# A change to a kernel

A Trainium2 kernel in raw Bass. Each change is traced through the code before it is run; then its result is given, and at the end why.

## The inputs

From the reference program:

~~~python
D_MODEL = 1024
BATCH = 1
SEQ = 512
DEPTH = 2
MEM_LEN = 256
BRANCH_WIDTH = D_MODEL // 2
N_BRANCH = 4
RWKV_HEAD_DIM = 64
RWKV_HEADS = BRANCH_WIDTH // RWKV_HEAD_DIM
RWKV_LORA = 64
RWKV_GN_EPS = 64e-5
MLA_NOPE = 64
MLA_ROPE = 32
MLA_V = 64
MLA_HEADS = BRANCH_WIDTH // MLA_V
MLA_Q_LORA = 3 * D_MODEL // 8
MLA_KV_LORA = D_MODEL // 4
ROPE_THETA = 10000.0
Q_BLOCK = 128
CONV_KERNEL = 31
XATTN_HEADS = 4
XATTN_HEAD_DIM = BRANCH_WIDTH // XATTN_HEADS
DEEPNORM_ALPHA = (2.0 * DEPTH) ** 0.25
DEEPNORM_BETA = (8.0 * DEPTH) ** -0.25
LN_EPS = 1e-5
RMS_EPS = 1e-6
MASK_VALUE = -1e30
RWKV_SHIFT_COLS = 3 * BRANCH_WIDTH + 2 * RWKV_LORA
SPLIT_SIZES = (
    RWKV_SHIFT_COLS, BRANCH_WIDTH,
    MLA_Q_LORA, MLA_KV_LORA, MLA_ROPE, BRANCH_WIDTH,
    2 * BRANCH_WIDTH, BRANCH_WIDTH,
    BRANCH_WIDTH, BRANCH_WIDTH,
    N_BRANCH * D_MODEL,
)
SPLIT_POINTS = tuple(int(s) for s in np.cumsum(SPLIT_SIZES)[:-1])
IN_COLS = int(sum(SPLIT_SIZES))
GRID_W = 64
def setup_inputs(seed=0):
    out = dict(first_inputs(seed))
    for name, value in second_inputs(seed + 1).items():
        if name != "x":
            out[name + "_2"] = value
    return out
def setup_inputs(seed=0):
    import zlib
    import numpy as np
    out = dict(_drawn_inputs(seed))
    spreads = {}
    factors = {'mem': 6.332,
     'b_gate': 8.0,
     'rwkv_w2': 8.0,
     'rwkv_a0': 8.0,
     'rwkv_a2': 2.762,
     'rwkv_k_k': 8.0,
     'rwkv_k_a': 8.0,
     'rwkv_lnx_g': 8.0,
     'rwkv_lnx_b': 8.0,
     'mla_q_norm': 8.0,
     'mla_w_uq': 5.014,
     'mla_kv_norm': 8.0,
     'mla_w_ukv': 3.745,
     'conv_b': 8.0,
     'conv_ln_g': 8.0,
     'conv_ln_b': 8.0,
     'xattn_w_mem_kv': 6.093,
     'ctx_2': 2.781,
     'b_ada_2': 2.886,
     'g_mix_2': 5.601,
     'g_ffn_2': 3.141,
     'q_gain_2': 8.0,
     'k_gain_2': 8.0,
     'pool_scale_2': 6.845}
    for name, (base, spread) in spreads.items():
        noise = np.random.default_rng([zlib.crc32(name.encode()), seed]).standard_normal(out[name].shape)
        drawn = base * np.exp(spread * noise) if base else spread * noise
        out[name] = __import__('jax').numpy.asarray(drawn.astype(out[name].dtype))
    for name, factor in factors.items():
        out[name] = (out[name] * factor).astype(out[name].dtype)
    return out
~~~

## The kernel

This version passes the check below. Parts that the changes do not touch are left out, as marked.

~~~python
from contextlib import ExitStack
import numpy as np
import concourse.bass as bass
from concourse import mybir
from concourse.alu_op_type import AluOpType as ALU
F32 = mybir.dt.float32
I32 = mybir.dt.int32
F32R = mybir.dt.float32r
ACT = mybir.ActivationFunctionType
AX_X = mybir.AxisListType.X
P = 128
T = 512
D = 1024
DK = D // P
W = 512
WT = W // P
NB = 4
LAYERS = 2
MEM = 256
CTX = 256
# ... lines 21 to 33 left out
for _name, _n in (("b_gate", 32), ("mu", 13), ("w0", 4), ("a0", 4), ("k_k", 4), ("k_a", 4), ("r_k", 4),
                  ("lnx_g", 4), ("lnx_b", 4), ("q_norm", 3), ("kv_norm", 2), ("conv_b", 4),
                  ("cln_g", 4), ("cln_b", 4), ("ln_g", 8), ("ln_b", 8), ("conv_w", WT * TAPS),
# ... lines 37 to 42 left out
for _name, _n in (("ident", 128), ("head_ones", 128), ("ones", 128), ("tri", 128), ("m0", 64),
                  ("lev", 6 * 64), ("eye", 64), ("causal", 128), ("swap", 32), ("freq", 1), ("sign", 1),
# ... lines 45 to 48 left out
STAGE_CHUNKS = (("rwkv", RW_TILES), ("mla", 6 + 3 + 2), ("conv", 8), ("xattn", 4 + 8), ("gates", 16),
                ("merge", 6 * 8), ("out", 8))
FIRST = {}
_at = 0
for _name, _n in STAGE_CHUNKS:
    FIRST[_name] = _at
# ... lines 55 to 61 stand in the diff
    def __call__(self, name):
        if name not in self.of:
            self.of[name] = self.handles[len(self.of)]
        return self.of[name]
class Stream:
    def __init__(self, W, source, is_split):
        self.ring, self.highs, self.lows, self.arrived, self.used, self.hi_made, self.lo_made = W
        self.source, self.splits = source, is_split
        self.sent = self.hi_at = self.lo_at = 0
    def send(self, sp, upto):
        for n in range(self.sent, upto):
            last = n - RING
            if last in self.splits:
                sp.wait_ge(self.lo_made, self.splits.index(last) + 1)
            elif last >= 0:
                sp.wait_ge(self.used, last + 1)
            sp.dma_start(self.ring[:, n % RING, :], self.source(n)).then_inc(self.arrived[n % RING], 16)
        self.sent = max(self.sent, upto)
    def hi(self, nc, act, upto):
        for n in range(self.hi_at, upto):
            if n in self.splits:
                s = self.splits.index(n)
                self.wait(act, n)
                if s >= PARTS:
                    act.wait_ge(self.used, self.splits[s - PARTS] + 1)
                nc.scalar.activation(self.high(n), self.chunk(n), ACT.Copy).then_inc(self.hi_made, 1)
        self.hi_at = max(self.hi_at, upto)
    def lo(self, nc, pool, upto):
        for n in range(self.lo_at, upto):
            if n in self.splits:
                pool.wait_ge(self.hi_made, self.splits.index(n) + 1)
                nc.gpsimd.tensor_tensor(self.low(n), self.chunk(n), self.high(n).bitcast(F32), ALU.subtract).then_inc(self.lo_made, 1)
        self.lo_at = max(self.lo_at, upto)
    def wait(self, eng, n):
        eng.wait_ge(self.arrived[n % RING], 16 * (n // RING + 1))
    def wait_high(self, pe, n):
        pe.wait_ge(self.hi_made, self.splits.index(n) + 1)
    def wait_split(self, pe, n):
        pe.wait_ge(self.lo_made, self.splits.index(n) + 1)
    def chunk(self, n):
        return self.ring[:, n % RING, :]
    def high(self, n):
        return self.highs[:, self.splits.index(n) % PARTS, :]
    def low(self, n):
        return self.lows[:, self.splits.index(n) % PARTS, :]
def with_high(nc, ps, high, xhigh, xlow, start, mark=None):
    mm = nc.tensor.matmul(ps, high, xhigh, start=start, stop=False)
    if mark is not None:
        mm.then_inc(mark, 1)
    nc.tensor.matmul(ps, high, xlow, start=False, stop=False)
def three(nc, ps, high, low, xhigh, xlow, start, stop, mark=None):
    mm = nc.tensor.matmul(ps, high, xhigh, start=start, stop=False)
    if mark is not None:
        mm.then_inc(mark, 1)
    nc.tensor.matmul(ps, high, xlow, start=False, stop=False)
    return nc.tensor.matmul(ps, low, xhigh, start=False, stop=stop)
def tile_of(chunk, k, m=P):
    return chunk[:, k * m:(k + 1) * m]
def build(nc, A):
    with ExitStack() as ctx:
        def sb(name, shape, dt=F32):
            return ctx.enter_context(nc.sbuf_tensor(name, shape, dt))
        pools = [[nc.alloc_semaphore(f"stage{p}_{i}") for i in range(50)] for p in range(2)]
        arrived = [nc.alloc_semaphore(f"chunk_arrived{i}") for i in range(RING)]
        used = nc.alloc_semaphore("chunks_used")
# ... lines 127 to 130 left out
        PS = ctx.enter_context(nc.psum_tensor("ps", [P, 8, 512], F32))
        turn = [0]
        def stage():
            turn[0] += 1
            return Names(pools[turn[0] % 2]), pools[(turn[0] + 1) % 2]
        WR = (sb("ring", [P, RING, CW]), sb("highs", [P, PARTS, CW], F32R), sb("lows", [P, PARTS, CW], F32R),
              arrived, used, hi_made, lo_made)
        mods = sb("mods", [P, LAYERS, 96])
        XH, XL = sb("x_high", [P, DK, T], F32R)[:, :, :], sb("x_low", [P, DK, T], F32R)[:, :, :]
        with ExitStack() as one:
            first(nc, one, A, PS, XH, XL, WR, mods, stage, loaded)
        with ExitStack() as two:
            second(nc, two, A, PS, XH, XL, WR, mods, stage, constants, stored)
def clear(sp, sems):
    for s in sems:
        sp.sem_clear(s)
class Pair:
    def __init__(self, query, key, value, nkeys, out, group, diagonal=None):
        self.query, self.key, self.value = query, key, value
        self.nkeys, self.out, self.group, self.diagonal = nkeys, out, group, diagonal
# ... lines 151 to 157 stand in the diff
    lead = 1 if wide else 2
    stats = small.rearrange("p (s u) -> p s u", s=4)
    first_batch, by_act, by_dve = [0], [0], [0]
    for p in pairs:
        first_batch.append(first_batch[-1] + len(p.batches))
# ... lines 163 to 165 left out
    for i, p in enumerate(pairs):
        half = len(p.batches) // 2
        copied += [("turned_act", by_act[i] + b + 1) for b in range(half)] + [("turned_dve", by_dve[i] + b + 1) for b in range(half)]
    ends = {p.group: i for i, p in enumerate(pairs)}
    def scores(i, u):
        n = pairs[i].nkeys
# ... lines 172 to 174 left out
    def prob(i, u):
        return probs[i % 3][:, u * pairs[i].nkeys:(u + 1) * pairs[i].nkeys]
# ... lines 177 to 181 left out
    with nc.Block() as block:
# ... lines 183 to 186 left out
        def _(pe):
            def make_scores(i):
                p = pairs[i]
                if i >= lead:
                    pe.wait_ge(S("probs"), 2 * (i - lead + 1))
# ... lines 192 to 208 left out
            def product(i):
# ... lines 210 to 212 left out
                if p.group >= 2:
                    pe.wait_ge(S("out"), p.group - 1)
# ... lines 215 to 218 left out
                mm.then_inc(S("product"), 1)
# ... lines 220 to 231 left out
        def _(act):
            def exponent(i):
                for u in range(2):
# ... lines 235 to 238 left out
                    nc.scalar.activation(prob(i, u), scores(i, u), ACT.Exp, scale=scale, bias=stats[:, 1, n:n + 1], accum_out=stats[:, 2, n:n + 1]).then_inc(S("probs"), 1)
            def turned_out(i):
                p = pairs[i]
                if i >= 2:
                    act.wait_ge(S("product"), i - 1)
                for b in range(len(p.batches) // 2):
                    u, kb, n = p.batches[b]
                    act.wait_ge(S("turned"), first_batch[i] + b + 1)
                    nc.scalar.activation(turned_prob(i, u, kb, n), PS[:, bank(i, b), 0:n * P], ACT.Copy).then_inc(S("turned_act"), 1)
            def finish(g):
                act.wait_ge(S("product"), ends[g] + 1)
                dst, view = results[g]
                nc.scalar.activation(dst, view(PS[:, 6 + g % 2, :]), ACT.Copy).then_inc(S("out"), 1)
            exponent(0)
            for i in range(N + 2):
                if not wide and i + 1 < N:
                    exponent(i + 1)
                if 1 <= i <= N:
# ... lines 257 to 266 stand in the diff
                    n = 2 * i + u
                    nc.gpsimd.tensor_scalar(prob(i, u), prob(i, u), stats[:, 3, n:n + 1], None, ALU.mult).then_inc(S("normed"), 1)
        @block.vector
        def _(dve):
            v = nc.vector
            def maximum(i):
                p = pairs[i]
                dve.wait_ge(S("scores"), i + 1)
                if p.diagonal is not None:
                    for u in range(2):
                        s = scores(i, u)[:, p.diagonal:p.diagonal + P]
                        v.tensor_tensor(s, s, causal, ALU.add).then_inc(S("causal"), 1)
                for u in range(2):
                    n = 2 * i + u
                    if p.diagonal is not None:
                        dve.wait_ge(S("causal"), n + 1)
                    v.tensor_reduce(stats[:, 0, n:n + 1], scores(i, u), AX_X, ALU.max).then_inc(S("max"), 1)
                    dve.wait_ge(S("max"), n + 1)
                    v.tensor_scalar(stats[:, 1, n:n + 1], stats[:, 0, n:n + 1], -scale, None, ALU.mult).then_inc(S("negmax"), 1)
            def invert(i):
                dve.wait_ge(S("probs"), 2 * i + 2)
                v.reciprocal(stats[:, 3, 2 * i:2 * i + 2], stats[:, 2, 2 * i:2 * i + 2]).then_inc(S("inverse"), 1)
            def turned_out(i):
                p = pairs[i]
                half = len(p.batches) // 2
                if i >= 2:
                    dve.wait_ge(S("product"), i - 1)
                for b in range(half, 2 * half):
# ... lines 295 to 310 stand in the diff
    xh = XH.bitcast(F32)
    used = WR[4]
    cst = sb("cst", [P, NCST])
    par = sb("par", [P, NPAR])
# ... lines 315 to 322 stand in the diff
    def par_col(name, k=0):
        a = PCOL[name] + k
        return par[:, a:a + 1]
    def XT(i, n=1, w=T):
        return X[:, i * T:(i + n) * T] if n == 1 else X[:, i * T:i * T + n * w].rearrange("p (n t) -> p n t", n=n)
    ident = C("ident", P)
    S, other = stage()
    with nc.Block() as block:
        @block.sync
        def _(sp):
            for k in range(0, DK, 2):
                sp.dma_start(X[:, (4 + k) * T:(6 + k) * T], A["xT"][:, k * T:(k + 2) * T]).then_inc(S(f"x_in{k}"), 16)
                if k == 0:
                    sp.dma_start(cst[:, :], A["cst1"]).then_inc(loaded, 16)
                    sp.dma_start(X[64:96, 0:T].bitcast(I32), A["pos"].partition_broadcast(32)).then_inc(loaded, 16)
# ... lines 338 to 373 left out
        def _(act):
            for k in range(DK):
                act.wait_ge(S(f"x_in{k // 2 * 2}"), 16)
                nc.scalar.activation(XH[:, k, :], XT(4 + k), ACT.Copy).then_inc(S("x_hi"), 1)
            act.wait_ge(S("angles"), 1)
            nc.scalar.activation(rope[64:96, 0, :], X[64:96, 3 * T:4 * T], ACT.Sin).then_inc(S("sines"), 1)
            nc.scalar.activation(rope[64:96, 1, :], X[64:96, T:2 * T], ACT.Sin).then_inc(S("sines"), 1)
        @block.gpsimd
        def _(pool):
            for k in range(DK):
                pool.wait_ge(S("x_hi"), k + 1)
                nc.gpsimd.tensor_tensor(XL[:, k, :], XT(4 + k), xh[:, k, :], ALU.subtract).then_inc(S("x_lo"), 1)
    with nc.Fori(0, LAYERS) as layer:
        stream = Stream(WR, lambda n: A["w1"][bass.ds(layer, 1), n, :, :].rearrange("l p c -> p (l c)"), SPLIT1)
        def gemm(pe, bank, n, rhs, done, m=P, base=0, wait_bank=None):
            stream.wait(pe, n)
            for k in range(DK):
                mm = nc.tensor.matmul(PS[base:base + m, bank, 0:rhs.shape[2]], tile_of(stream.chunk(n), k)[:, 0:m],
                                      rhs[:, k, :], start=(k == 0), stop=(k == DK - 1))
                if k == 0 and n:
                    mm.then_inc(used, 1)
            mm.then_inc(done, 1)
        def gemm3(pe, bank, n, xh, xl, done):
            stream.wait_high(pe, n)
            for k in range(DK):
                with_high(nc, PS[:, bank, :], tile_of(stream.high(n), k), xh[:, k, :], xl[:, k, :], k == 0, used if k == 0 and n else None)
            stream.wait_split(pe, n)
            for k in range(DK):
                mm = nc.tensor.matmul(PS[:, bank, :], tile_of(stream.low(n), k), xh[:, k, :], start=False, stop=(k == DK - 1))
            mm.then_inc(done, 1)
        n0 = FIRST["rwkv"]
# ... lines 405 to 414 left out
        S, other = stage()
# ... lines 416 to 637 left out
        S, other = stage()
# ... lines 639 to 856 left out
        n0 = FIRST["mla"]
        QL, QN = XT(4, 5), XT(9, 5)
        SQ, KP, RST = XT(14, 5), XT(19), XT(20, 2)
# ... lines 860 to 862 left out
        S, other = stage()
# ... lines 864 to 887 left out
                    mm = nc.tensor.matmul(PS[:, bank, :], C("ones", P), SQ[:, t, :], start=t in (0, 3), stop=t in (2, 4))
# ... lines 889 to 1023 left out
        n0, nx, ng = FIRST["conv"], FIRST["xattn"], FIRST["gates"]
        H0 = X[:, 0:4 * (T + TAPS - 1)].rearrange("p (c t) -> p c t", c=4)
        SGM, ACC, Y0, SQ, RST = XT(5, 4), XT(9, 4), XT(13, 4), XT(17, 4), XT(21)
        QX, KX, VX = XT(22, 4), X[:, 26 * T:28 * T].rearrange("p (h t) -> p h t", h=4), XT(28, 2)
        memT = XT(44, 8, MEM)
        GNOW, GLATER = XT(30, 4), XT(34, 8)
        S, other = stage()
        with nc.Block() as block:
# ... lines 1032 to 1071 left out
                    mm = nc.tensor.matmul(PS[:, 0, :], C("ones", P), ACC[:, c, :], start=(c == 0), stop=(c == 3))
# ... lines 1073 to 1075 left out
                    mm = nc.tensor.matmul(PS[:, 1, :], C("ones", P), SQ[:, c, :], start=(c == 0), stop=(c == 3))
                mm.then_inc(S("sumsq"), 1)
            @block.scalar
            def _(act):
                a = nc.scalar
                stream.hi(nc, act, n0 + 7)
                for c in range(4):
                    act.wait_ge(S("u"), 4 + c + 1)
                    a.activation(SGM[:, c, :], PS[:, 4 + c, :], ACT.Sigmoid).then_inc(S("gate"), 1)
                    stream.hi(nc, act, n0 + 8 + c)
                for t in range(10):
# ... lines 1087 to 1090 left out
                    act.wait_ge(S("product"), t + 1)
                    dst, src = ((QX[:, t, :], PS[:, 4 + t % 4, :]) if t < 4 else (KX[:, t - 4, :], PS[:, 4 + t % 4, 0:MEM]) if t < 8
                                else (VX[:, t - 8, :], PS[:, 4 + t - 8, :]))
                    a.activation(dst, src, ACT.Copy).then_inc(S("evicted"), 1)
                stream.hi(nc, act, ng + 2)
                for t in range(16):
                    act.wait_ge(S("gate_product"), t + 1)
                    if 4 <= t < 8:
                        act.wait_ge(S("gated"), t - 3)
                    a.activation(GNOW[:, t % 4, :] if t < 8 else GLATER[:, t - 8, :], PS[:, 4 + t % 4, :], ACT.Silu).then_inc(S("silu"), 1)
                    stream.hi(nc, act, ng + min(t + 3, 16 + 1))
                for c in range(4):
                    act.wait_ge(S("centred"), c + 1)
                    a.activation(SQ[:, c, :], Y0[:, c, :], ACT.Square).then_inc(S("sq"), 1)
                act.wait_ge(S("sumsq"), 1)
                a.activation(RST, PS[:, 1, :], ACT.Ln, scale=1.0 / W, bias=C("eps", 1, 2)).then_inc(S("log"), 1)
                act.wait_ge(S("log"), 1)
                a.activation(RST, RST, ACT.Exp, scale=-0.5).then_inc(S("rstd"), 1)
                for c in range(4):
                    act.wait_ge(S("normed"), c + 1)
                    a.activation(BR[:, 8 + c, :], Y0[:, c, :], ACT.Silu, scale=par_col("cln_g", c), bias=par_col("cln_b", c)).then_inc(S("branch"), 1)
            @block.vector
            def _(dve):
                v = nc.vector
                v.memset(H0[:, :, 0:TAPS - 1], 0.0).then_inc(S("pad"), 1)
                for c in range(4):
                    dve.wait_ge(S("gate"), c + 1)
# ... lines 1118 to 1120 left out
                for tap in range(TAPS):
                    for c in range(4):
# ... lines 1123 to 1126 left out
                        else:
                            dve.wait_ge(S("tap"), 4 * (tap - 1) + c + 1)
                            ins = v.scalar_tensor_tensor(out=ACC[:, c, :] if tap == TAPS - 1 else acc, in0=H0[:, c, tap:tap + T], scalar=w, in1=acc,
                                                         op0=ALU.mult, op1=ALU.add)
# ... lines 1131 to 1133 left out
                for c in range(4):
                    v.scalar_tensor_tensor(out=Y0[:, c, :], in0=PS[:, 0, :], scalar=-1.0 / W, in1=ACC[:, c, :], op0=ALU.mult, op1=ALU.add).then_inc(S("centred"), 1)
                dve.wait_ge(S("rstd"), 1)
                dve.wait_ge(S("centred"), 4)
                for c in range(4):
                    dve.wait_ge(S("sq"), c + 1)
                    v.tensor_tensor(Y0[:, c, :], Y0[:, c, :], RST, ALU.mult).then_inc(S("normed"), 1)
            @block.gpsimd
            def _(pool):
                stream.lo(nc, pool, ng + 2)
                for t in range(16):
                    if t < 8:
# ... lines 1146 to 1167 stand in the diff
            def _(sp):
                clear(sp, other)
                for c in range(2):
                    sp.dma_start(CB[:, c, :], A["cond"][c].partition_broadcast(P)).then_inc(S("cond"), 16)
                for t in range(48):
                    stream.send(sp, n0 + t + RING)
                    if t >= 4:
                        sp.wait_ge(S("ada"), 2 * (t - 3))
                    sp.dma_start(rows_of(t), A["ada"][bass.ds(layer, 1), t, :, :].rearrange("l p c -> p (l c)")).then_inc(S(f"rows{t % 4}"), 16)
# ... lines 1177 to 1232 stand in the diff
                        dve.wait_ge(S(f"rows{t % 4}"), 16 * (t // 4 + 1))
                        for c in range(2):
                            if 2 * t + c:
# ... lines 1236 to 1252 stand in the diff
            def _(sp):
                clear(sp, other)
                stream.send(sp, n0 + 8)
            @block.tensor
            def _(pe):
# ... lines 1258 to 1264 stand in the diff
                    pe.wait_ge(S("sq"), t + 1)
                    mm = nc.tensor.matmul(PS[:, 5, :], C("ones", P), SQ[:, t, :], start=(t == 0), stop=(t == 7))
                mm.then_inc(S("sumsq"), 1)
# ... lines 1268 to 1274 stand in the diff
                    a.activation(SQ[:, t, :], RR[:, t, :], ACT.Square).then_inc(S("sq"), 1)
                act.wait_ge(S("sumsq"), 1)
                a.activation(RST, PS[:, 5, :], ACT.Ln, scale=1.0 / D, bias=C("eps", 1, 2)).then_inc(S("log"), 1)
                act.wait_ge(S("log"), 1)
                a.activation(RST, RST, ACT.Exp, scale=-0.5).then_inc(S("rstd"), 1)
                for t in range(8):
                    act.wait_ge(S("normed"), t + 1)
# ... lines 1282 to 1293 stand in the diff
                    dve.wait_ge(S("residual_high"), t + 1)
                    v.scalar_tensor_tensor(out=RR[:, t, :], in0=XL[:, t, :].bitcast(F32), scalar=DEEP_ALPHA, in1=RR[:, t, :], op0=ALU.mult, op1=ALU.add).then_inc(S("residual"), 1)
                    if t:
                        dve.wait_ge(S("residual"), t + 1)
                        if t > 1:
                            dve.wait_ge(S("run"), t - 1)
                        v.tensor_tensor(RUN, RR[:, 0, :] if t == 1 else RUN, RR[:, t, :], ALU.add).then_inc(S("run"), 1)
                dve.wait_ge(S("sum"), 1)
                for t in range(8):
                    v.scalar_tensor_tensor(out=RR[:, t, :], in0=PS[:, 4, :], scalar=-1.0 / D, in1=RR[:, t, :], op0=ALU.mult, op1=ALU.add).then_inc(S("centred"), 1)
                dve.wait_ge(S("rstd"), 1)
                for t in range(8):
                    dve.wait_ge(S("sq"), t + 1)
                    v.tensor_tensor(RR[:, t, :], RR[:, t, :], RST, ALU.mult).then_inc(S("normed"), 1)
                def low(t):
                    if t % 2 or t == 6:
                        dve.wait_ge(S("x_high"), t + 1)
                        v.tensor_tensor(XL[:, t, :], SQ[:, t, :], xh[:, t, :], ALU.subtract).then_inc(S("x_low"), 1)
                for t in range(8):
                    dve.wait_ge(S("x_new"), t + 1)
                    v.tensor_copy(XH[:, t, :], SQ[:, t, :]).then_inc(S("x_high"), 1)
# ... lines 1315 to 1320 stand in the diff
            def _(sp):
                clear(sp, other)
                clear(sp, WR[3])
                clear(sp, WR[4:])
# ... lines 1325 to 1337 left out
for _name, _n in (("ident", 128), ("head_ones", 128), ("ones", 128), ("swap", 128), ("eps", 1), ("cos", T), ("sin", T), ("cs64", 256),
# ... lines 1339 to 1350 left out
def second(nc, ctx, A, PS, XH, XL, WR, mods, stage, constants, stored):
    def sb(name, shape, dt=F32):
        return ctx.enter_context(nc.sbuf_tensor(name, shape, dt))
# ... lines 1354 to 1360 left out
    def C(name, n=1, k=0):
        a = CCOL2[name] + k
        return cst[:, a:a + n]
    def par_col(name, k=0, n=1):
        a = PCOL2[name] + k
        return par[:, a:a + n]
    def tiles_of(X, i, n=1, w=T):
        a = X[:, i * T:i * T + n * w]
        return a if n == 1 else a.rearrange("p (n t) -> p n t", n=n)
    ident = C("ident", P)
# ... lines 1371 to 1373 left out
    for layer in range(LAYERS):
        update = layer < LAYERS - 1
        stream = Stream(WR, lambda n: A["w2"][layer, n, :, :], list(range(NCHUNK2)))
        used = WR[4]
        room = ExitStack()
        mixed = room.enter_context(nc.sbuf_tensor(f"mixed{layer}", [P, 12 * T], F32))
        lower = ExitStack()
        Y = lower.enter_context(nc.sbuf_tensor(f"tiles{layer}", [P, 32 * T], F32))
        above = ExitStack()
        HC, HCL = (above.enter_context(nc.sbuf_tensor(f"context_{part}{layer}", [P, DK, CTX], F32R))[:, :, :] for part in ("high", "low"))
        def XT(i, n=1, w=T):
            return tiles_of(Y, i, n, w)
# ... lines 1386 to 1389 left out
        def gemm(pe, n, outs, ready=None):
            stream.wait_high(pe, n)
            for i, (ps, high, low, done) in enumerate(outs):
                for k in range(DK):
                    if ready is not None:
                        ready(pe, full[i], k)
                    with_high(nc, ps, tile_of(stream.high(n), k), high[:, k, :], low[:, k, :], k == 0, mark(n, i == 0 and k == 0))
            stream.wait_split(pe, n)
            for i, (ps, high, low, done) in enumerate(outs):
                for k in range(DK):
                    mm = nc.tensor.matmul(ps, tile_of(stream.low(n), k), high[:, k, :], start=False, stop=(k == DK - 1))
                mm.then_inc(done, 1)
# ... lines 1402 to 1420 left out
                    nc.tensor.matmul(PS[:, 3, 0:1], C("ones", P), C("ones"), start=True, stop=True).then_inc(used, 1)
# ... lines 1422 to 1424 left out
                        nc.tensor.matmul(PS[:, s["bank"], 0:n], C("ones", P), stats[nm][:, :], start=True, stop=True).then_inc(self.S("summed" + nm), 1)
# ... lines 1426 to 1428 left out
                            nc.tensor.matmul(PS[:, s["bank"], 0:n], C("ones", P), self.slots[nm][:, t % (4 if nm == "x" else 8), :], start=(t == 0), stop=(t == DK - 1)).then_inc(self.S("summed" + nm), 1)
# ... lines 1430 to 1509 left out
                            mm = three(nc, PS[:, s["bank"] + banks[j], 0:s["n"]], tile_of(stream.high(n + j), k), tile_of(stream.low(n + j), k),
                                       s["h"][:, k, :], s["l"][:, k, :], k == 0, k == DK - 1, mark)
# ... lines 1512 to 1515 left out
        n0 = FIRST2["in"]
# ... lines 1517 to 1536 left out
        S, other = stage()
        norm = Norm(S, 0, SH1, streams, Y[:, 18 * T:28 * T], layer > 0)
        with nc.Block() as block:
# ... lines 1540 to 1606 left out
            def _(dve):
                v = nc.vector
                def rotate(i):
                    dst = items[i][3]
# ... lines 1611 to 1633 left out
            def _(act):
# ... lines 1635 to 1647 left out
                for j, t in enumerate(tiles):
                    for s in streams:
# ... lines 1650 to 1653 left out
                        dst = where[s["name"]][t[0]]
# ... lines 1655 to 1657 left out
                        else:
                            dst = dst[:, t[1], :]
# ... lines 1660 to 1674 left out
        S, other = stage()
        with nc.Block() as block:
# ... lines 1677 to 1682 left out
            def _(pool):
# ... lines 1684 to 1689 left out
                for s in full:
# ... lines 1691 to 1695 left out
                    for c in range(2):
# ... lines 1697 to 1699 left out
                        lo, hi = s2[0:64, 8:8 + n], s4[64:128, 8:8 + n]
                        if c:
                            link(g.tensor_tensor(s8[:, 4:w - 4], s4[:, 2:w - 6], s4[:, 6:w - 2], ALU.add))
                            link(g.tensor_tensor(s2[64:128, 8:8 + n], s8[64:128, 4:4 + n], s8[64:128, 12:12 + n], ALU.add))
                            lo, hi = s8[0:64, 8:8 + n], s2[64:128, 8:8 + n]
# ... lines 1705 to 1764 left out
        pairs = [self_pair(p, q) for p in range(4) for q in range(T // P)]
        results = [(MX[:, p, :], lambda bank: bank) for p in range(4)]
# ... lines 1767 to 1771 left out
        def project(first, kt, rhs, gate, split=(), squares=None):
# ... lines 1773 to 1776 left out
            with nc.Block() as block:
# ... lines 1778 to 1782 left out
                def _(pe):
                    for m in range(8):
# ... lines 1785 to 1790 left out
                        for n, ks in segments.items():
                            if (m * kt + ks[0]) % 8 == 0:
                                stream.wait_split(pe, n)
                            for i, s in enumerate(full):
                                high, low = rhs[s["name"]]
# ... lines 1796 to 1799 left out
                                    mm = three(nc, PS[:, s["bank"] + m % 4, 0:s["n"]], tile_of(stream.high(n), b), tile_of(stream.low(n), b),
                                               high[:, k, :], low[:, k, :], k == 0, k == kt - 1, mark(n, i == 0 and b == 0))
# ... lines 1802 to 1835 left out
                        nc.vector.tensor_tensor(low, x, high.bitcast(F32), ALU.subtract).then_inc(S("low" + nm), 1)
# ... lines 1837 to 1849 left out
        with nc.sbuf_tensor(f"mixed_parts{layer}", [P, 24 * T], F32R) as parts:
            MH, ML, MHc, MLc = tiles_of(parts, 0, 8), tiles_of(parts, 8, 8), tiles_of(parts, 16, 8, CTX), tiles_of(parts, 20, 8, CTX)
# ... lines 1852 to 1854 left out
            with nc.sbuf_tensor(f"output_squares{layer}", [P, 3 * T], F32) as sq:
                project(FIRST2["out"], 8, {"x": (MH, ML), "c": (MHc, MLc)}, GA1, split, {"x": tiles_of(sq, 0, 2), "c": tiles_of(sq, 2, 2, CTX)})
        room.close()
        HC, HCL = (room.enter_context(nc.sbuf_tensor(f"context_again_{part}{layer}", [P, DK, CTX], F32R))[:, :, :] for part in ("high", "low"))
# ... lines 1859 to 1865 left out
        for part in range(2):
# ... lines 1867 to 1869 left out
            with nc.Block() as block:
# ... lines 1871 to 1888 left out
                def _(act):
                    def high(t):
                        for s in full:
                            act.wait_ge(S("act" + s["name"]), t + 1)
                            nc.scalar.activation(FFN[s["name"]][0][:, t, :], PR[s["name"]][:, t % 2, :], ACT.Copy).then_inc(S("high" + s["name"]), 1)
# ... lines 1894 to 1908 left out
                def _(pool):
                    def low(t):
                        for s in full:
                            pool.wait_ge(S("high" + s["name"]), t + 1)
                            nc.gpsimd.tensor_tensor(FFN[s["name"]][1][:, t, :], PR[s["name"]][:, t % 2, :], FFN[s["name"]][0][:, t, :].bitcast(F32), ALU.subtract).then_inc(S("low" + s["name"]), 1)
# ... lines 1914 to 1920 left out
                def _(dve):
                    if norm is not None:
                        norm.vector(dve)
                    for t in range(FH):
                        for s in full:
                            dve.wait_ge(S("silu" + s["name"]), t + 1)
                            dve.wait_ge(S("up" + s["name"]), t + 1)
                            if t >= 2:
                                dve.wait_ge(S("low" + s["name"]), t - 1)
# ... lines 1930 to 1932 left out
        S, other = stage()
# ... lines 1934 to 1939 left out
    S, other = stage()
# ... lines 1941 to 1958 left out
def chunks1(I, l):
# ... lines 1960 to 1970 left out
    for a in (0, 3, 6):
        out.append(fill(np.concatenate(heads[a:a + 3], 1)))
    ukv = I["mla_w_ukv"][l].reshape(256, 8, 128)
    out.append(np.concatenate([blocks(ukv[:, h, :64]) for h in range(8)], 1))
# ... lines 1975 to 1978 left out
    out += [blocks(mk[:, t * P:(t + 1) * P]) for t in range(4)]
    out += [blocks(mk[k * 256:(k + 1) * 256, 512:]) for k in range(4)]
    for name in ("rw_g", "mla_g", "conv_g", "xg"):
        out += [cols(name, t) for t in range(4)]
    ob = I["w_o_branch"][l]
# ... lines 1984 to 1990 stand in the diff
    return v.reshape(-1, P).T
def params1(I, l):
    out = np.zeros((P, NPAR), np.float32)
    def put(name, a):
        out[:, PCOL[name]:PCOL[name] + a.shape[1]] = a
    put("b_gate", colsof(I["b_gate"][l].reshape(-1)))
# ... lines 1997 to 2001 left out
    put("conv_w", I["conv_w"][l].reshape(TAPS, WT, P).transpose(2, 1, 0).reshape(P, WT * TAPS))
    put("w2a2", np.concatenate([I["rwkv_w2"][l], I["rwkv_a2"][l]], 0))
    return out
def consts1():
# ... lines 2006 to 2019 left out
    for lv in range(6):
        n = 1 << lv
        t, s = half[:, None], half[None, :]
        low = (t // (2 * n) == s // (2 * n)) & ((t // n) % 2 == 1) & ((s // n) % 2 == 0)
# ... lines 2024 to 2062 left out
    for part in range(2):
# ... lines 2064 to 2089 left out
def counts(n):
    t = np.arange(n)
    out = np.zeros((P, 2, n), np.float32)
    for g, w in enumerate((2, 4, 8, 16)):
        lo, hi = np.clip(t - w // 2, 0, n), np.clip(t + w - w // 2, 0, n)
# ... lines 2095 to 2150 left out
~~~

## The check

Each version is built for the chip and then run in the instruction-level simulator with its race detector on. The run must end, and the outputs must be finite and agree with the reference within bounds. A version can fail by a data race, a semaphore race, a deadlock, NaN or inf, wrong values, a read of memory that it has not written, or a refusal by the build. The simulator fills memory that was never written with NaN and refuses most reads of bytes that still belong to an earlier tile. The race detector takes semaphore waits and drains, with what follows from them, as order. Queue order serves between TensorE's matmuls and transposes, except in the row-tile case below; on another engine it does not order a compute instruction's write after an earlier compute instruction's read, whatever the distance. It also counts as data races, when nothing orders them, two engines on one PSUM bank and 32-partition quadrant, reads included; two matmuls from different row tiles of one tiling mode into one bank and quadrant; and two Pool instructions in which different Q7 cores both read or both write the same 16 partitions, the cores being counted from each operand's start partition. A wait on an engine's compute instruction covers its earlier compute instructions. Most reads of SBUF or PSUM bytes last written under another tensor's name are refused, padding included.

## Change 1, to the kernel above

~~~diff
--- before.py
+++ after.py
@@ -55,7 +55,7 @@
     _at += _n
 NCHUNK1 = _at
 SPLIT1 = [FIRST[_name] + _i for _name, _n in (("rwkv", RW_TILES), ("mla", 6), ("conv", 8), ("xattn", 4), ("gates", 16)) for _i in range(_n)]
-SPLIT1 += [FIRST["merge"] + _i for _i in range(48) if _i % 3]
+SPLIT1 += [FIRST["merge"] + _i for _i in range(48 + 8)]
 class Names:
     def __init__(self, handles):
         self.handles, self.of = handles, {}
@@ -151,7 +151,7 @@
         self.blocks = nkeys // P
         per = 3 if self.blocks > 4 else 4
         self.batches = [(u, k, min(per, self.blocks - k)) for u in range(2) for k in range(0, self.blocks, per)]
-def attention(nc, stage, PS, ident, causal, pairs, results, scale, probs, probsT, small):
+def attention(nc, stage, PS, ident, causal, pairs, results, scale, probs, probsT, small, gates=None, opening=None):
     S, other = stage()
     N = len(pairs)
     wide = max(p.nkeys for p in pairs) > 512
@@ -257,10 +257,12 @@
                     turned_out(i - 1)
                 if wide and i + 1 < N:
                     exponent(i + 1)
-                if i >= 2 and ends[pairs[i - 2].group] == i - 2:
+                if gates is None and i >= 2 and ends[pairs[i - 2].group] == i - 2:
                     finish(pairs[i - 2].group)
         @block.gpsimd
         def _(pool):
+            if opening is not None:
+                opening(S)
             for i in range(N):
                 pool.wait_ge(S("inverse"), i + 1)
                 for u in range(2):
@@ -295,16 +297,22 @@
                     u, kb, n = p.batches[b]
                     dve.wait_ge(S("turned"), first_batch[i] + b + 1)
                     v.tensor_copy(turned_prob(i, u, kb, n), PS[:, bank(i, b), 0:n * P]).then_inc(S("turned_dve"), 1)
+            def finish(g):
+                dve.wait_ge(S("product"), ends[g] + 1)
+                dst, view = results[g]
+                v.tensor_tensor(dst, view(PS[:, 6 + g % 2, :]), gates[g], ALU.mult).then_inc(S("out"), 1)
             maximum(0)
-            for i in range(N + 1):
+            for i in range(N + 2):
                 if not wide and i + 1 < N:
                     maximum(i + 1)
                 if i < N:
                     invert(i)
                 if wide and i + 1 < N:
                     maximum(i + 1)
-                if i >= 1:
+                if 1 <= i <= N:
                     turned_out(i - 1)
+                if gates is not None and i >= 2 and ends[pairs[i - 2].group] == i - 2:
+                    finish(pairs[i - 2].group)
 def first(nc, ctx, A, PS, XH, XL, WR, mods, stage, loaded):
     def sb(name, shape, dt=F32):
         return ctx.enter_context(nc.sbuf_tensor(name, shape, dt))
@@ -315,8 +323,9 @@
     oneless = sb("oneless", [P, 4])
     chunk_decays = sb("chunk_decays", [P, 4 * NCH])
     rope = sb("rope", [P, 2, T])
-    BR = sb("BR", [P, NB * WT, T])
-    X = sb("X", [P, 48 * T])
+    room = ExitStack()
+    BR = room.enter_context(nc.sbuf_tensor("BR", [P, NB * WT, T], F32))
+    X = room.enter_context(nc.sbuf_tensor("X", [P, 48 * T], F32))
     def C(name, n=1, k=0):
         a = CCOL[name] + k
         return cst[:, a:a + n]
@@ -1146,22 +1155,32 @@
                         pool.wait_ge(S("silu"), t + 1)
                         nc.gpsimd.tensor_tensor(BR[:, t, :], BR[:, t, :], GNOW[:, t % 4, :], ALU.mult).then_inc(S("gated"), 1)
                     stream.lo(nc, pool, ng + min(t + 3, 16 + 1))
+        def gate_conv(S):
+            for c in range(4):
+                nc.gpsimd.tensor_tensor(BR[:, 8 + c, :], BR[:, 8 + c, :], GLATER[:, c, :], ALU.mult).then_inc(S("conv_gated"), 1)
         def memory_pair(p, q):
             return Pair(lambda u: QX[:, 2 * p + u, q * P:(q + 1) * P], lambda u: KX[:, 2 * p + u, :],
                         lambda u, kb: VX[:, kb, (2 * p + u) * P:(2 * p + u + 1) * P], MEM,
                         lambda u, bank: bank[:, (2 * u + q % 2) * P:(2 * u + q % 2 + 1) * P], 2 * p + q // 2)
         attention(nc, stage, PS, ident, None, [memory_pair(p, q) for p in range(2) for q in range(4)],
                   [(BR[:, 12 + 2 * (g // 2):14 + 2 * (g // 2), 256 * (g % 2):256 * (g % 2) + 256], lambda bank: bank.rearrange("p (u t) -> p u t", u=2)) for g in range(4)],
-                  128.0 ** -0.5, [XT(0), XT(1), XT(2)], [XT(4), XT(5)], XT(14))
+                  128.0 ** -0.5, [XT(0), XT(1), XT(2)], [XT(4), XT(5)], XT(14),
+                  [GLATER[:, 4 + 2 * (g // 2):6 + 2 * (g // 2), 256 * (g % 2):256 * (g % 2) + 256] for g in range(4)], gate_conv)
+        room.close()
         n0 = FIRST["merge"]
-        MG = XT(12, 8)
+        room = ExitStack()
+        BL, BH = (room.enter_context(nc.sbuf_tensor(f"branches_{part}", [P, NB * WT, T], F32R))[:, :, :] for part in ("low", "high"))
+        Y = room.enter_context(nc.sbuf_tensor("merging", [P, 32 * T], F32))
+        def YT(i, n=1):
+            return Y[:, i * T:(i + n) * T] if n == 1 else Y[:, i * T:(i + n) * T].rearrange("p (n t) -> p n t", n=n)
+        whole = BL.bitcast(F32)
+        GATE, WEIGHTED, MG = YT(0, 4), YT(4, 4), YT(8, 8)
+        AD = WEIGHTED[:, 0, 0:96].rearrange("p (m c) -> p m c", c=2)
+        PROD, CB = Y[:, 24 * T:26 * T], Y[:, 26 * T:30 * T].rearrange("p (c k) -> p c k", c=2)
         def gate_chunk(i):
-            return n0 + 6 * (i // 4) + 3 * (i % 4 // 2) + 1 + i % 2
-        AD = X[:, 4 * T:4 * T + 96].rearrange("p (m c) -> p m c", c=2)
-        CB = X[:, 30 * T:34 * T].rearrange("p (c k) -> p c k", c=2)
-        PROD = X[:, 28 * T:30 * T]
+            return n0 + 6 * (i // 4) + 3 * (i % 4 // 2) + i % 2
         def rows_of(t):
-            return X[:, (20 + 2 * (t % 4)) * T:(22 + 2 * (t % 4)) * T]
+            return Y[:, (16 + 2 * (t % 4)) * T:(18 + 2 * (t % 4)) * T]
         S, other = stage()
         with nc.Block() as block:
             @block.sync
@@ -1177,56 +1196,64 @@
             @block.tensor
             def _(pe):
                 for m in range(8):
-                    for n in range(4):
-                        i = 4 * m + n
-                        o = n0 + 6 * m + 3 * (n // 2)
-                        if i >= 4:
-                            pe.wait_ge(S("weighted"), i - 3)
-                        if n % 2 == 0:
-                            stream.wait(pe, o)
-                        bank = 4 + i % 4
-                        if n % 2 == 0:
-                            for nn in (n, n + 1):
-                                if 4 * m + nn >= 4:
-                                    pe.wait_ge(S("weighted"), 4 * m + nn - 3)
-                                if m == 0 and nn >= 2:
-                                    pe.wait_ge(S("gated"), 4 * (nn - 1))
-                                for k in range(4):
-                                    mm = nc.tensor.matmul(PS[:, 4 + (4 * m + nn) % 4, :], stream.chunk(o)[:, (nn % 2) * 512 + k * P:(nn % 2) * 512 + (k + 1) * P],
-                                                          BR[:, 4 * nn + k, :], start=(k == 0), stop=(k == 3))
-                                    if nn == n and k == 0:
-                                        mm.then_inc(used, 1)
-                                mm.then_inc(S("product"), 1)
-                        if i >= 4:
-                            pe.wait_ge(S("gate"), i - 3)
-                        gemm3(pe, i % 4, gate_chunk(i), XH, XL, S("gate_product"))
+                    for n in (0, 2):
+                        for i in (4 * m + n, 4 * m + n + 1):
+                            if i >= 4:
+                                pe.wait_ge(S("gate"), i - 3)
+                            gemm3(pe, i % 4, gate_chunk(i), XH, XL, S("gate_product"))
+                        o = n0 + 6 * m + 3 * (n // 2) + 2
+                        stream.wait_high(pe, o)
+                        for nn in (n, n + 1):
+                            if m:
+                                pe.wait_ge(S("weighted"), 4 * m + nn - 3)
+                            for k in range(4):
+                                if m == 0:
+                                    pe.wait_ge(S("branch_low"), 4 * nn + k + 1)
+                                with_high(nc, PS[:, 4 + nn, :], tile_of(stream.high(o), 4 * (nn % 2) + k), BH[:, 4 * nn + k, :], BL[:, 4 * nn + k, :],
+                                          k == 0, used if nn == n and k == 0 else None)
+                        stream.wait_split(pe, o)
+                        for nn in (n, n + 1):
+                            for k in range(4):
+                                mm = nc.tensor.matmul(PS[:, 4 + nn, :], tile_of(stream.low(o), 4 * (nn % 2) + k), BH[:, 4 * nn + k, :], start=False, stop=(k == 3))
+                            mm.then_inc(S("product"), 1)
             @block.scalar
             def _(act):
+                def branch_high(b):
+                    nc.scalar.activation(BH[:, b, :], whole[:, b, :], ACT.Copy).then_inc(S("branch_high"), 1)
                 stream.hi(nc, act, gate_chunk(1) + 1)
+                for b in range(8):
+                    branch_high(b)
                 act.wait_ge(S("cond"), 32)
                 nc.scalar.activation(CB, CB, ACT.Silu).then_inc(S("silu_c"), 1)
+                stream.hi(nc, act, gate_chunk(1) + 2)
                 for i in range(32):
                     act.wait_ge(S("gate_product"), i + 1)
                     if i >= 4:
                         act.wait_ge(S("weighted"), i - 3)
-                    nc.scalar.activation(XT(i % 4), PS[:, i % 4, :], ACT.Sigmoid, bias=par_col("b_gate", 8 * (i % 4) + i // 4)).then_inc(S("gate"), 1)
-                    stream.hi(nc, act, min(gate_chunk(i + 2) + 1, n0 + 48))
+                    nc.scalar.activation(GATE[:, i % 4, :], PS[:, i % 4, :], ACT.Sigmoid, bias=par_col("b_gate", 8 * (i % 4) + i // 4)).then_inc(S("gate"), 1)
+                    if i < 2:
+                        for b in range(8 + 4 * i, 12 + 4 * i):
+                            branch_high(b)
+                    stream.hi(nc, act, min(gate_chunk(i + 2) + (1 if i % 2 else 2), n0 + 48 + 1))
             @block.vector
             def _(dve):
                 v = nc.vector
+                for b in range(16):
+                    dve.wait_ge(S("branch_high"), b + 1)
+                    v.tensor_tensor(BL[:, b, :], whole[:, b, :], BH[:, b, :].bitcast(F32), ALU.subtract).then_inc(S("branch_low"), 1)
                 for i in range(32):
                     m, n = i // 4, i % 4
                     dve.wait_ge(S("gate"), i + 1)
                     dve.wait_ge(S("product"), i + 1)
-                    dst = MG[:, m, :] if n == 0 else XT(8 + i % 4)
+                    dst = MG[:, m, :] if n == 0 else WEIGHTED[:, n, :]
                     if i >= 4 and n:
                         dve.wait_ge(S("merged"), 3 * m - 3 + n)
-                    v.tensor_tensor(dst, PS[:, 4 + i % 4, :], XT(i % 4), ALU.mult).then_inc(S("weighted"), 1)
+                    v.tensor_tensor(dst, PS[:, 4 + i % 4, :], GATE[:, i % 4, :], ALU.mult).then_inc(S("weighted"), 1)
                     if n:
                         dve.wait_ge(S("weighted"), i + 1)
                         if n > 1:
                             dve.wait_ge(S("merged"), 3 * m + n - 1)
-                        v.tensor_tensor(MG[:, m, :], MG[:, m, :], XT(8 + i % 4), ALU.add).then_inc(S("merged"), 1)
+                        v.tensor_tensor(MG[:, m, :], MG[:, m, :], WEIGHTED[:, n, :], ALU.add).then_inc(S("merged"), 1)
                     if i == 0:
                         dve.wait_ge(S("silu_c"), 1)
                     for t in range(min(48, 48 * i // 28), min(48, 48 * (i + 1) // 28)):
@@ -1236,17 +1263,17 @@
                                 dve.wait_ge(S("ada"), 2 * t + c)
                             v.tensor_tensor_reduce(PROD, rows_of(t), CB[:, c, :], 1.0, 0.0, ALU.mult, ALU.add, AD[:, t, c:c + 1]).then_inc(S("ada"), 1)
                 dve.wait_ge(S("ada"), 96)
-                v.tensor_copy(mods[:, bass.ds(layer, 1), :].rearrange("p l m -> p (l m)"), X[:, 4 * T:4 * T + 96]).then_inc(S("mods"), 1)
+                v.tensor_copy(mods[:, bass.ds(layer, 1), :].rearrange("p l m -> p (l m)"), WEIGHTED[:, 0, 0:96]).then_inc(S("mods"), 1)
             @block.gpsimd
             def _(pool):
-                stream.lo(nc, pool, gate_chunk(1) + 1)
-                for t in range(8):
-                    nc.gpsimd.tensor_tensor(BR[:, 8 + t, :], BR[:, 8 + t, :], GLATER[:, t, :], ALU.mult).then_inc(S("gated"), 1)
-                    if t == 3:
-                        stream.lo(nc, pool, gate_chunk(2) + 1)
-                stream.lo(nc, pool, n0 + 48)
+                stream.lo(nc, pool, n0 + 48 + 1)
+        room.close()
         n0 = FIRST["out"]
-        RR, SQ, RST, RUN = XT(0, 8), XT(8, 8), XT(16), XT(21)
+        room = ExitStack()
+        MH, ML = (room.enter_context(nc.sbuf_tensor(f"merged_{part}", [P, DK, T], F32R))[:, :, :] for part in ("high", "low"))
+        RR, SQ = (room.enter_context(nc.sbuf_tensor(name, [P, DK, T], F32))[:, :, :] for name in ("residuals", "residual_squares"))
+        Y = room.enter_context(nc.sbuf_tensor("merged", [P, 32 * T], F32))
+        MG, RST, RUN = YT(8, 8), YT(0), YT(1)
         S, other = stage()
         with nc.Block() as block:
             @block.sync
@@ -1258,7 +1285,17 @@
                 for t in range(8):
                     if t >= 4:
                         pe.wait_ge(S("residual"), t - 3)
-                    gemm(pe, t % 4, n0 + t, MG, S("product"))
+                    if t == 0:
+                        stream.wait_high(pe, n0)
+                        for k in range(DK):
+                            pe.wait_ge(S("merged_low"), k + 1)
+                            with_high(nc, PS[:, 0, :], tile_of(stream.high(n0), k), MH[:, k, :], ML[:, k, :], k == 0, used if k == 0 else None)
+                        stream.wait_split(pe, n0)
+                        for k in range(DK):
+                            mm = nc.tensor.matmul(PS[:, 0, :], tile_of(stream.low(n0), k), MH[:, k, :], start=False, stop=(k == DK - 1))
+                        mm.then_inc(S("product"), 1)
+                    else:
+                        gemm3(pe, t % 4, n0 + t, MH, ML, S("product"))
                 pe.wait_ge(S("run"), 7)
                 nc.tensor.matmul(PS[:, 4, :], C("ones", P), RUN, start=True, stop=True).then_inc(S("sum"), 1)
                 for t in range(8):
@@ -1268,7 +1305,13 @@
             @block.scalar
             def _(act):
                 a = nc.scalar
-                a.activation(XT(22)[:, 0:1], C("ones"), ACT.Ln).then_inc(S("table"), 1)
+                for k in range(DK):
+                    a.activation(MH[:, k, :], MG[:, k, :], ACT.Copy).then_inc(S("merged_high"), 1)
+                    if k == 1:
+                        stream.hi(nc, act, n0 + 2)
+                for t in range(3, 9):
+                    stream.hi(nc, act, n0 + t)
+                a.activation(YT(2)[:, 0:1], C("ones"), ACT.Ln).then_inc(S("table"), 1)
                 act.wait_ge(S("table"), 1)
                 for t in range(8):
                     act.wait_ge(S("centred"), t + 1)
@@ -1282,12 +1325,16 @@
                     a.activation(SQ[:, t, :], RR[:, t, :], ACT.Identity, scale=par_col("ln_g", t), bias=par_col("ln_b", t)).then_inc(S("x_new"), 1)
             @block.gpsimd
             def _(pool):
+                stream.lo(nc, pool, n0 + 8)
                 for t in range(0, 6, 2):
                     pool.wait_ge(S("x_high"), t + 1)
                     nc.gpsimd.tensor_tensor(XL[:, t, :], SQ[:, t, :], xh[:, t, :], ALU.subtract).then_inc(S("x_low_pool"), 1)
             @block.vector
             def _(dve):
                 v = nc.vector
+                for k in range(DK):
+                    dve.wait_ge(S("merged_high"), k + 1)
+                    v.tensor_tensor(ML[:, k, :], MG[:, k, :], MH[:, k, :].bitcast(F32), ALU.subtract).then_inc(S("merged_low"), 1)
                 for t in range(8):
                     dve.wait_ge(S("product"), t + 1)
                     v.scalar_tensor_tensor(out=RR[:, t, :], in0=xh[:, t, :], scalar=DEEP_ALPHA, in1=PS[:, t % 4, :], op0=ALU.mult, op1=ALU.add).then_inc(S("residual_high"), 1)
@@ -1315,6 +1362,7 @@
                     if t:
                         low(t - 1)
                 low(7)
+        room.close()
         S, other = stage()
         with nc.Block() as block:
             @block.sync
@@ -1984,7 +2032,7 @@
     for m in range(8):
         o = [blocks(ob[n][:, m * P:(m + 1) * P]) for n in range(4)]
         g = [cols("merge", 8 * n + m) for n in range(4)]
-        out += [np.concatenate(o[0:2], 1), g[0], g[1], np.concatenate(o[2:4], 1), g[2], g[3]]
+        out += [g[0], g[1], np.concatenate(o[0:2], 1), g[2], g[3], np.concatenate(o[2:4], 1)]
     out += [blocks(I["w_out"][l][:, m * P:(m + 1) * P]) for m in range(8)]
     return np.stack(out)
 def colsof(v):
~~~

### Trace

1. Hunks in order.
- `SPLIT1`: all 56 merge and out chunks become split chunks.
- `attention`: new arguments `gates`, `opening`; with gates, `finish` moves to DVE (banks 6, 7, `S("out")`); the DVE loop runs to N+2.
- `first`: `BR` and `X` move into a closable `room`, still before `nc.Fori`.
- `gate_conv` on Pool; `GLATER` slices passed as gates.
- Merge set-up: `room.close()`, new tensors `branches_low`, `branches_high` (F32R) and `merging`; `whole = BL.bitcast(F32)`; `GATE, WEIGHTED, MG, AD, PROD, CB, rows_of` move to `Y`; `gate_chunk` loses its +1.
- Merge PE: gates first, then three-pass products into banks 4+nn; waits on `branch_low`.
- Merge ACT and DVE: `branch_high`, `branch_low`, new `stream.hi` limits.
- Merge Pool: only `stream.lo`.
- Out stage: new `merged_high`, `merged_low`, `residuals`, `residual_squares`, `merged`; `MG = YT(8, 8)` rebinds; splits on ACT and DVE.
- Host: chunk order becomes g0, g1, o01, g2, g3, o23.

2. `attention` with gates. The memory pairs give groups 0,0,1,1,2,2,3,3, so `ends` = {0:1, 1:3, 2:5, 3:7} and N = 8. `finish` fires at i = 3, 5, 7, 9, which `range(N + 2)` reaches. At i = 3 DVE waits `product >= 2`, after `turned_out(2)`. Product 1's own waits are on the turned copies of pair 1, issued at i = 2. PE reuses bank 6 for group 2 after `pe.wait_ge(S("out"), p.group - 1)` = 1, raised by `finish(0)` at i = 3, before DVE waits on anything that depends on product 4. No cycle forms. The instruction has one PSUM input, which the Trainium skill, "PSUM — Partial Sum Buffer", allows VectorE. `dst` and the gate are both [P, 2, 256], and `GLATER[:, 4..8]` pairs with `BR[:, 12..16]`, as `BR[:, 8 + t] * GLATER[:, t]` did for t = 4..7. ACT no longer touches banks 6 and 7 here.

3. `gate_conv`. It reads `BR[:, 8..12]` and `GLATER[:, 0..4]`, written in the preceding block, and each instruction touches its own column. The attention scratch `XT(0..2)`, `XT(4..5)`, `XT(14)` does not overlap `XT(34, 8)`. Input and output start at partition 0, so each Q7 core keeps its own 16 partitions. Nothing else in the block touches `BR[:, 8..12]`.

4. Space. `BR` is 16·512·4 = 32768 bytes per partition and `X` is 48·512·4 = 98304, total 131072. Merge: `branches_low` 32768 + `branches_high` 32768 + `merging` 65536 = 131072. Out: four tensors of 16384 + `merged` 65536 = 131072. The peak is unchanged, so no space refusal follows.

5. Dtypes. `BH`, `BL`, `MH`, `ML` are F32R, written by an ACT Copy and a DVE subtract. The matmuls pair F32R weights from `highs` and `lows` with F32R moving operands, one bank of 512 columns each. The DVE input `BH.bitcast(F32)` is a 4-byte view starting at partition 0. Every operand is in a memory its engine can reach.

6. Who writes `branches_low` before its first read? The first read is `branch_high(0)`: `nc.scalar.activation(BH[:, b, :], whole[:, b, :], ACT.Copy)`, with `whole = BL.bitcast(F32)`. The only writer of `BL` is DVE's `v.tensor_tensor(BL[:, b, :], whole[:, b, :], ...)`, which comes after `dve.wait_ge(S("branch_high"), b + 1)`, so after this read. No DMA or copy moves `BR` into `BL`. The change relies on `BL`, allocated first and 32768 bytes long, landing on the bytes that `BR` held. Two cases follow. If it lands there, those bytes were last written under the name `BR`, by the Pool gating and the DVE `finish`. If it lands elsewhere in the freed range, they were written under `X` or never. The check refuses most reads of bytes last written under another tensor's name, and a read of memory that was not written fails too, so this ACT Copy's read is refused in both cases. It occurs in layer 0, on every schedule, right after `stream.hi(nc, act, gate_chunk(1) + 1)`.

7. The out stage repeats the pattern. `MG = YT(8, 8)` is evaluated after `Y` rebinds to `merged`. `a.activation(MH[:, k, :], MG[:, k, :], ACT.Copy)` reads bytes at offset 65536 + 16384, last written under `merging`. The offsets match the merge stage's `MG`, but the name does not. This is a second refusal of the same kind, met later than step 6.

8. Is anything in the merge block refused or stuck earlier? `gate_chunk(0..3)` = n0, n0+1, n0+3, n0+4, and o = n0+2, n0+5, matching the host order. ACT first makes highs of n0 and n0+1; PE's `gemm3` for i = 0, 1 needs them and their lows from Pool. The mark for n0 raises `used` at its first matmul. `stream.hi(..., gate_chunk(1) + 2)` adds n0+2, waiting `used` for the split PARTS earlier. The value of PARTS is left out, so that wait cannot be worked out. It comes after the read of step 6 in ACT's program anyway. At i = 0 the limit is `gate_chunk(2) + 2` = n0+5; at i = 1 it is `gate_chunk(3) + 1` = n0+5; at i = 30 it is `min(gate_chunk(32) + 2, n0 + 49)` = n0+49, so chunk n0+48 is split here, and SP sends up to n0+47+RING.

9. Banks in merge. PE overwrites bank i%4 after `gate >= i - 3`, which is ACT's read of trip i−4. Banks 4+nn wait `weighted >= 4m + nn - 3`; for m = 1, nn = 0 that is 1, DVE's read at i = 0. `product` increments in the order nn = 0..3, matching `dve.wait_ge(S("product"), i + 1)`. DVE's write of `BL[:, b]` follows ACT's read of it through `branch_high >= b + 1`. PE reads `BH` and `BL` after `branch_low >= 4nn + k + 1`, up to 16 at nn = 3, k = 3. The highs for b = 8..15 are made at ACT trips 0 and 1, which need only `gate_product` 1 and 2, so DVE's opening loop can finish.

10. `AD` now sits in `WEIGHTED[:, 0, 0:96]`. For n == 0 the destination is `MG`, so slot 0 of `WEIGHTED` has no other writer, and the final copy waits `ada >= 96`. The removed Pool block took the `gated` increments and PE's `gated` waits with it; the gating now happens in the earlier block.

11. Out stage counts. `merged_low >= k + 1` guards t = 0 for k = 0..7; later `gemm3` calls follow in PE's queue after those waits. `stream.hi` reaches n0+8 and `stream.lo` reaches n0+8, covering all eight chunks. These close.

12. Weighing. Steps 2 to 5 and 8 to 11 show no refusal, race or cycle in the printed lines. The read of `whole[:, 0, :]` under the name `branches_low`, before any write under that name, is certain on every schedule and is met first. The read of `merged` in step 7 ranks second. The forecast is a refused read of memory that still holds another tensor's data.

Verdict before the run: it reads memory that it has not written, or goes out of bounds (chance of passing: 5 in 100).

### Result

The version read memory that it had not written, or went out of bounds.

~~~text
RuntimeError: Attempt to read data for sbuf tensor branches_low (id: 19) accessed memory that's potentially conflicting with
  - BR (line 327, 
~~~

## Trying a fix

Step 6 found this fault: the message's `branches_low` (id 19) is the tensor read through `whole`, and `BR`, allocated at its line 327, last wrote those bytes. The message is cut after that number. Step 7 names the same slip in `merged`. A repair must keep `BR` and the merged tiles under their writing name.

~~~diff
--- before.py
+++ after.py
@@ -325,5 +325,5 @@
     rope = sb("rope", [P, 2, T])
     room = ExitStack()
-    BR = room.enter_context(nc.sbuf_tensor("BR", [P, NB * WT, T], F32))
+    BR = sb("BR", [P, NB * WT, T])
     X = room.enter_context(nc.sbuf_tensor("X", [P, 48 * T], F32))
     def C(name, n=1, k=0):
@@ -1171,15 +1171,15 @@
         room = ExitStack()
         BL, BH = (room.enter_context(nc.sbuf_tensor(f"branches_{part}", [P, NB * WT, T], F32R))[:, :, :] for part in ("low", "high"))
-        Y = room.enter_context(nc.sbuf_tensor("merging", [P, 32 * T], F32))
+        Y = room.enter_context(nc.sbuf_tensor("merging", [P, 16 * T], F32))
         def YT(i, n=1):
             return Y[:, i * T:(i + n) * T] if n == 1 else Y[:, i * T:(i + n) * T].rearrange("p (n t) -> p n t", n=n)
-        whole = BL.bitcast(F32)
-        GATE, WEIGHTED, MG = YT(0, 4), YT(4, 4), YT(8, 8)
+        whole = BR
+        GATE, WEIGHTED, MG = BR[:, 0:4, :], BR[:, 4:8, :], BR[:, 8:16, :]
         AD = WEIGHTED[:, 0, 0:96].rearrange("p (m c) -> p m c", c=2)
-        PROD, CB = Y[:, 24 * T:26 * T], Y[:, 26 * T:30 * T].rearrange("p (c k) -> p c k", c=2)
+        PROD, CB = Y[:, 8 * T:10 * T], Y[:, 10 * T:14 * T].rearrange("p (c k) -> p c k", c=2)
         def gate_chunk(i):
             return n0 + 6 * (i // 4) + 3 * (i % 4 // 2) + i % 2
         def rows_of(t):
-            return Y[:, (16 + 2 * (t % 4)) * T:(18 + 2 * (t % 4)) * T]
+            return Y[:, 2 * (t % 4) * T:(2 + 2 * (t % 4)) * T]
         S, other = stage()
         with nc.Block() as block:
@@ -1231,4 +1231,6 @@
                     if i >= 4:
                         act.wait_ge(S("weighted"), i - 3)
+                    else:
+                        act.wait_ge(S("branch_low"), i + 1)
                     nc.scalar.activation(GATE[:, i % 4, :], PS[:, i % 4, :], ACT.Sigmoid, bias=par_col("b_gate", 8 * (i % 4) + i // 4)).then_inc(S("gate"), 1)
                     if i < 2:
@@ -1242,4 +1244,5 @@
                     dve.wait_ge(S("branch_high"), b + 1)
                     v.tensor_tensor(BL[:, b, :], whole[:, b, :], BH[:, b, :].bitcast(F32), ALU.subtract).then_inc(S("branch_low"), 1)
+                dve.wait_ge(S("branch_low"), 16)
                 for i in range(32):
                     m, n = i // 4, i % 4
@@ -1268,11 +1271,8 @@
             def _(pool):
                 stream.lo(nc, pool, n0 + 48 + 1)
-        room.close()
         n0 = FIRST["out"]
-        room = ExitStack()
-        MH, ML = (room.enter_context(nc.sbuf_tensor(f"merged_{part}", [P, DK, T], F32R))[:, :, :] for part in ("high", "low"))
-        RR, SQ = (room.enter_context(nc.sbuf_tensor(name, [P, DK, T], F32))[:, :, :] for name in ("residuals", "residual_squares"))
-        Y = room.enter_context(nc.sbuf_tensor("merged", [P, 32 * T], F32))
-        MG, RST, RUN = YT(8, 8), YT(0), YT(1)
+        MH, ML = BH[:, 0:8, :], BH[:, 8:16, :]
+        RR, SQ = YT(0, 8), YT(8, 8)
+        RST, RUN = BR[:, 0, :], BR[:, 1, :]
         S, other = stage()
         with nc.Block() as block:
@@ -1312,5 +1312,5 @@
                 for t in range(3, 9):
                     stream.hi(nc, act, n0 + t)
-                a.activation(YT(2)[:, 0:1], C("ones"), ACT.Ln).then_inc(S("table"), 1)
+                a.activation(BR[:, 2, 0:1], C("ones"), ACT.Ln).then_inc(S("table"), 1)
                 act.wait_ge(S("table"), 1)
                 for t in range(8):
~~~

`BR` outlives `X`, so both splits read bytes under their writer's name. `BR`, `branches_low`, `branches_high` and `merging` take 4 x 32768 = 131072 bytes, the old peak. The new reuse of `BR` is ordered by `branch_low`: ACT waits i + 1, DVE waits 16. Those 16 need only ACT trips 0 and 1. Left-out lines that keep data in `X` across a layer, and numeric bounds, remain the risk, so a pass is likelier than not. Chance of passing: 77 in 100.

The patched version passed the check.

The run confirms that keeping `BR` allocated and `MG` inside it ends the refusal; it does not isolate the new waits, and nothing was run on a chip. The patch cures the fault, giving up the separate out-stage tensors and making DVE's first product wait for all 16 lows. "A repair must keep" is too strong: a copy would also do. "Those 16 need only ACT trips 0 and 1" omits the eight `branch_high` calls before the loop.

## Why change 1 failed

The deciding rule is the check's: most reads of bytes last written under another tensor's name are refused, this ACT Copy's among them, whatever address the new tensor gets. Before the change `BR` and `X` stayed allocated through `first`, and `MG = XT(12, 8)` lay in `X`, so the reads of both stages used the name that had written the bytes.

On a chip, with equal sizes and first allocation, `branches_low` likely starts where `BR` did and the read would find the branch values (not run), so likely only the checker objects.

The trace in hindsight. Step 6 decided it by asking who writes `branches_low` before `branch_high(0)` reads `whole`; the message names `BR` before it is cut, which is the first of its two cases. Step 9 overstates one point: ACT trips 0 and 1 do not need only `gate_product` 1 and 2, since the `stream.hi` calls before the loop and at the end of trip 0 put waits on `used` and `arrived` ahead of trip 1 in ACT's program; the result does not turn on it.

Step 4 assumed that freed space is reused, and step 7 that it is reallocated from the same base. Step 5 took F32R writes from ACT and DVE as legal without a cited rule, and the patched version, which keeps such writes, passed. Step 8 is also wrong that ACT first makes the high of n0 in the merge block: n0 is now a split chunk, and the earlier block's last `stream.hi` limit, `ng + 17`, is n0+1, so that block already makes it and the merge block starts with n0+1; the result does not turn on this. Step 8 left the `PARTS` wait open; the patched version keeps the `stream.hi` limits and ran to the end, so that wait does not deadlock there. Step 7's read of `merged` was never reached in a run, as the patch removed that tensor along with the first fault.

To carry over. When a change frees an SBUF tensor and allocates a new one to carry data across stages, check that every byte the new tensor reads was last written under its own name; data meant to survive can stay in a tensor that remains allocated, or be copied while it still is.
